# A change to a kernel

A Trainium2 kernel in raw Bass for eight cores. Each change is traced through the code before it is run; then its result is given, and at the end why.

## The inputs

From the reference program:

~~~python
D_MODEL = 1024
BATCH = 4
SEQ = 4096
DEPTH = 1
MEM_LEN = 256
FOX_HEAD_DIM = 64
FOX_WIDTH = D_MODEL // 2
FOX_HEADS = FOX_WIDTH // FOX_HEAD_DIM
HGRN_KDIM = 128
HGRN_VDIM = 128
HGRN_WIDTH = D_MODEL - FOX_WIDTH
HGRN_HEADS = HGRN_WIDTH // HGRN_VDIM
IN_COLS = 3 * FOX_WIDTH + FOX_HEADS + 4 * HGRN_WIDTH
XATTN_HEADS = 4
XATTN_HEAD_DIM = D_MODEL // XATTN_HEADS
D_FF = 2816
CONV_WIDTH = 3
Q_BLOCK = 128
HGRN_CHUNK = 64
LN_EPS = 1e-5
RMS_EPS = 1e-6
ALPHA = (2.0 * DEPTH) ** 0.25
BETA = (8.0 * DEPTH) ** -0.25
def setup_inputs(seed: int = 0) -> dict:
    key = jax.random.key(seed)
    ks = jax.random.split(key, 24)
    f32 = jnp.float32
    nrm = lambda k, shp, s: jax.random.normal(k, shp, f32) * s
    d_is = D_MODEL ** -0.5
    col_scale = jnp.concatenate([
        jnp.ones((2 * FOX_WIDTH,), f32), jnp.full((FOX_WIDTH,), BETA, f32),
        jnp.ones((FOX_HEADS + 2 * HGRN_WIDTH,), f32), jnp.full((HGRN_WIDTH,), BETA, f32),
        jnp.ones((HGRN_WIDTH,), f32)])
    kv_scale = jnp.concatenate([jnp.ones((D_MODEL,), f32), jnp.full((D_MODEL,), BETA, f32)])
    return {
        'x': nrm(ks[0], (BATCH, SEQ, D_MODEL), 1.0),
        'mem': nrm(ks[1], (BATCH, MEM_LEN, D_MODEL), 1.0),
        'w_in': nrm(ks[2], (DEPTH, D_MODEL, IN_COLS), d_is) * col_scale,
        'b_fox_f': jax.random.uniform(ks[3], (DEPTH, FOX_HEADS), f32, 1.0, 4.0),
        'hgrn_lb_logits': nrm(ks[4], (DEPTH + 1, HGRN_WIDTH), 0.5),
        'hgrn_norm_g': 1.0 + nrm(ks[5], (DEPTH, HGRN_WIDTH), 0.02),
        'w_out': nrm(ks[6], (DEPTH, D_MODEL, D_MODEL), d_is * BETA),
        'ln1_g': 1.0 + nrm(ks[7], (DEPTH, D_MODEL), 0.02),
        'ln1_b': nrm(ks[8], (DEPTH, D_MODEL), 0.02),
        'xa_wq': nrm(ks[9], (DEPTH, D_MODEL, D_MODEL), d_is),
        'xa_wkv': nrm(ks[10], (DEPTH, D_MODEL, 2 * D_MODEL), d_is) * kv_scale,
        'xa_wo': nrm(ks[11], (DEPTH, D_MODEL, D_MODEL), d_is * BETA),
        'ln2_g': 1.0 + nrm(ks[12], (DEPTH, D_MODEL), 0.02),
        'ln2_b': nrm(ks[13], (DEPTH, D_MODEL), 0.02),
        'ffn_w_up': nrm(ks[14], (DEPTH, D_MODEL, 2 * D_FF), d_is),
        'ffn_conv_w': nrm(ks[15], (DEPTH, CONV_WIDTH, 2 * D_FF), CONV_WIDTH ** -0.5),
        'ffn_conv_b': nrm(ks[16], (DEPTH, 2 * D_FF), 0.02),
        'ffn_w_down': nrm(ks[17], (DEPTH, D_FF, D_MODEL), D_FF ** -0.5 * BETA),
        'ln3_g': 1.0 + nrm(ks[18], (DEPTH, D_MODEL), 0.02),
        'ln3_b': nrm(ks[19], (DEPTH, D_MODEL), 0.02),
    }
~~~

## The kernel

This version passes the check below. Parts that the changes do not touch are left out, as marked.

~~~python
from contextlib import ExitStack
import numpy as np
import concourse.bass as bass
import concourse.mybir as mybir
from concourse.bass_utils import run_bass_kernel_spmd
F32 = mybir.dt.float32
BF16 = mybir.dt.bfloat16
AF = mybir.ActivationFunctionType
ALU = mybir.AluOpType
D = 1024
NCH = 8
TCTX = 4096
SEG = 514
TP = 4 * SEG
# ... lines 15 to 35 left out
        self.sem, self.by, self.start, self.of = sem, by, start, of
        self.n, self.at, self.known = start, {}, False
    def __call__(self, *event):
        self.n += self.by
        self.at[event] = self.n
        return self.sem, self.by
    def past(self, *event):
        return self.sem, (self.at[event] if self.known else 1)
class Ring:
    def __init__(self, banks):
        self.banks, self.n, self.left, self.of = banks, 0, {}, {}
    def next(self, drained, *event, tag=None):
        i = self.banks[self.n % len(self.banks)]
        self.n += 1
        before = self.left.get(i)
        self.left[i] = (drained, event)
        self.of[event if tag is None else (tag, *event)] = i
        return i, before
# ... lines 54 to 69 left out
def build_program():
    nc = bass.Bass("TRN2", target_bir_lowering=False)
    dt_in = lambda n, sh: nc.dram_tensor(n, sh, F32, kind="ExternalInput").ap()
# ... lines 73 to 76 left out
    memP = dt_in("memP", [128, NCH * 256])
    wslab = dt_in("wslab", [68, 128, D])
# ... lines 79 to 90 left out
    with ExitStack() as es:
        uid = [0]
        def T(n, sh, dt, stack=es):
            uid[0] += 1
            return stack.enter_context(nc.sbuf_tensor("sb%d_%s" % (uid[0], n), sh, dt))
        spare = {"engine": [], "pool": [], "sp": []}
        def signals(names, of="engine"):
            out = []
            for n in names.split():
                if spare[of]:
                    sem, start = spare[of].pop(0)
                else:
                    uid[0] += 1
                    sem, start = es.enter_context(nc.semaphore("s%d_%s" % (uid[0], n))), 0
                out.append(Signal(sem, 1 if of == "engine" else 16, start, of))
            return out
        def stage(sigs, rings, pe, act, dve, pool, sp):
            run(nc, sigs, rings, pe, act, dve, pool, sp)
            for s in sigs:
                spare[s.of].append((s.sem, s.n))
        ps = [es.enter_context(nc.psum_tensor("ps%d" % i, [128, 512], F32)) for i in range(8)]
        pb = [p.bitcast(BF16) for p in ps]
        pp = T("pp", [128, PP_N], F32)
        cst = T("cst", [128, C_N], BF16)
        ones_v = T("ones_v", [128, 128], BF16)
        ones_1 = T("ones_1", [128, 128], BF16)
        lbt = T("lbt", [128, 16], F32)
        nbf = T("nbf", [128, 1], F32)
        ident = cst[:, C_ID:C_ID + 128]
        Ah = T("Ah", [128, NCH, 8], BF16)
        A = T("A", [128, NCH, TP], BF16)
        BASE = nc.sbuf_base - NCH * TP * 2
        TOP = nc.sbuf_usable_end // 64 * 64
        SLOT = 2064 * 2
        W = nc.alloc_sbuf_tensor_at("W", [128, NCH, D], BF16, offset=TOP - 5 * SLOT)
        def mix():
            with ExitStack() as es_m:
                def at(n, sh, dt, offset):
# ... lines 129 to 143 stand in the diff
                Qh = [M("Qh%d" % i, [128, 8], BF16) for i in range(2)]
                wff = M("wff", [128, NCH, 96], BF16)
                sel = M("sel", [96, 1024], BF16)
# ... lines 147 to 168 left out
                qr = M("qr", [128, 512], F32)
# ... lines 170 to 179 left out
                sth = M("sth", [128, 2], BF16)
                osb = M("osb", [128, 512], F32)
                osq = M("osq", [128, 512], BF16)
# ... lines 183 to 205 stand in the diff
                    return 8 * (n % 4) + 8
                STEPS = [(n, s) for n in range(16) for s in range(n_steps(n))]
                FIRST = {n: t for t, (n, s) in reversed(list(enumerate(STEPS)))}
# ... lines 209 to 212 left out
                def do(t, *phase):
                    plan.setdefault(t, []).append(phase)
                def fill(t, hold, *phase):
                    while True:
                        free = [b for b in busy if all(t + hold <= t0 or t >= t1 for t0, t1 in busy[b])]
                        if free:
                            b = min(free, key=lambda b: max([t1 for t0, t1 in busy[b] if t1 <= t], default=-100))
                            busy[b].append((t, t + hold))
                            bank_of[phase] = b
                            do(t, *phase)
                            return t
                        t += 1
                gates_at, f_end, drain, lg_at = {}, {}, {}, {}
                for n in range(16):
# ... lines 227 to 238 left out
                    for i, ph in enumerate(todo):
# ... lines 240 to 247 left out
                        if ph[0] == "gate":
                            gates_at[ph[1]] = t
                            do(t + 2, "scan", ph[1])
                            do(t + 3, "split", ph[1])
                            if ph[1] % 2:
                                do(t + 4, "own", ph[1])
                        elif ph == ("turn", b):
                            do(t + 2, "wq", j)
                        elif ph == ("f", n, 0):
                            f0_at = t
                        elif ph == ("f", n, 1):
                            f_at = t + 1
                        elif ph == ("g", n):
                            do(t + 2, "lg", n)
                            lg_at[n] = t + 2
                            if n < 15:
# ... lines 264 to 270 stand in the diff
                    if n:
                        assert bundle_end <= FIRST[n] + 1, (n, bundle_end, FIRST[n])
                    f_end[n] = f_at
                on = {}
                def put(t, *phase):
                    on[phase] = t
                    do(t, *phase)
                    return t
                def behind(t, *phase):
                    return max(t, on.get(phase, -100) + 1)
# ... lines 281 to 329 left out
                    t = fill(FIRST[n] + n_steps(n) + 2, 1, "ot", n)
                    do(t + 1, "ot_d", n)
                for n in range(1, 16):
                    assert drain["f", n, 0] > max(on["kd", n - 1], on["ktl", n - 1]), (n, drain["f", n, 0], on["kd", n - 1], on["ktl", n - 1])
                    assert drain["qr", n] > on["qe", n - 1], (n, drain["qr", n], on["qe", n - 1])
                    if n > 1:
                        assert drain["vi", n, 0, 0] > max(on["o", n - 2], on["ho", n - 2])
                        assert drain["g", n] > on["mixed", n - 2] and lg_at[n] > on["comb", n - 2]
                    assert on["comb", n] > lg_at[n] and on["qt", n] > drain["qr", n], n
                for p in range(4):
                    t = FIRST[4 * p + 3] + 6
                    do(t - 2, "mh", p)
                    t = fill(t, 1, "hs", p)
                    do(t, "hs_o", p)
                    do(t + 1, "hs_d", p)
                    do(t + 2, "hx", p)
                    t = fill(t + 4, 1, "hv", p)
# ... lines 347 to 355 stand in the diff
                def bank(*phase):
                    return ps[bank_of[phase]]
                left = {}
                def take(e, phase, drained, *event):
                    b = bank_of[phase]
                    before = left.get(b)
                    left[b] = (drained, event)
                    if before:
                        e.wait_ge(*before[0].past(*before[1]))
                    return ps[b]
                def go(e, phases, t):
                    for ph in plan.get(t, ()):
                        if ph[0] in phases:
                            phases[ph[0]](e, *ph[1:])
# ... lines 370 to 372 left out
                def pool_load(e, n, k):
                    e.wait_ge(*(g_ps.past(n - 1) if k else f_ps.past(n - 1, 0)))
                    e.dma_start(out=flat(xb[k]), in_=xP[2 * (n % 4) + k]).then_inc(*x_in[k](n))
                def pool_load_p(e, p):
                    if p >= 2:
                        e.wait_ge(*proj_ps.past("vi", 4 * (p - 2) + 3, 1, 1))
# ... lines 379 to 384 stand in the diff
                def pool_mh(e, p):
                    if p == 0:
                        e.wait_ge(*ckd.past(6))
# ... lines 388 to 398 left out
                def pool_keys(e, n):
# ... lines 400 to 409 left out
                def pool_states(e, n, k):
                    a, b = ((1, 5), (5, 9), (9, 10))[k]
                    e.wait_ge(*state.past(n, (3, 7, 8)[k]))
                    if k == 0 and n:
                        e.wait_ge(*o_ps.past(n - 1))
                        e.wait_ge(*ho_ps.past(n - 1))
                    e.tensor_copy(out=Sbf[:, a:b, :], in_=Sal[:, a:b, :]).then_inc(*state_b(n, k))
                def pool_mixed(e, n):
                    p, j = n // 4, n % 4
                    e.wait_ge(*gained.past(n))
                    e.tensor_tensor(out=A[:, 4 + p, SEG * j + 2:SEG * j + SEG], in0=osb[:], in1=gf[n % 2][:],
                                    op=ALU.mult).then_inc(*mixed(n))
                def pool(e):
                    e.dma_start(out=flat(wff), in_=wffP).then_inc(*wff_in())
                    e.dma_start(out=flat(xb[0]), in_=xP[0]).then_inc(*x_in[0](0))
                    e.dma_start(out=flat(WA[0]), in_=winA[0]).then_inc(*wa_in[0](0))
                    e.dma_start(out=flat(WB[0]), in_=winB[0]).then_inc(*wb_in[0](0))
                    e.dma_start(out=cst[:], in_=cst_d).then_inc(*cst_in())
                    e.dma_start(out=flat(xb[1]), in_=xP[1]).then_inc(*x_in[1](0))
                    e.dma_start(out=flat(xh), in_=xhP).then_inc(*xh_in())
# ... lines 430 to 436 stand in the diff
                    e.wait_ge(*w_out_in.past())
                def pe_scores(e, t):
                    n, s = STEPS[t]
# ... lines 440 to 447 left out
                    if p == 0 and s == 8 * j + 4:
                        e.wait_ge(*split.past("F2", j))
                        if j == 0:
                            e.wait_ge(*sel_in.past())
                    i = [0, 0]
                    for x in range(2):
                        i[x], before = sring.next(p_exp, t, x)
                        if before:
                            e.wait_ge(*before[0].past(*before[1]))
                    for x in range(2):
# ... lines 458 to 460 left out
                        if not diag:
                            mm.then_inc(*s_ps(t, x))
                    if diag:
                        for x in range(2):
                            h = 2 * p + x
                            e.matmul(ps[i[x]][:, 0:512 - off], sel[:, 128 * h:128 * h + 128], F2[j][:, off:512], start=False, stop=False)
                            e.matmul(ps[i[x]][:, 0:128], ident, cst[:, C_TRI:C_TRI + 128], start=False, stop=True).then_inc(*s_ps(t, x))
                def pe_values(e, t):
# ... lines 469 to 471 left out
                    first = 8 * j + 4
# ... lines 473 to 476 left out
                    if s >= 8 * j:
                        e.wait_ge(*proj.past("vi", n, (s - 8 * j) // 4, s % 4 // 2))
                    for x in range(2):
                        e.wait_ge(*p_exp.past(t, x))
# ... lines 481 to 486 left out
                        mm.then_inc(*pv(t, x))
# ... lines 488 to 524 left out
                    mm.then_inc(*proj_ps("vi", n, k, half))
# ... lines 526 to 591 left out
                    e.transpose(pb[bank_of["ht", p]][:, 0:8], Onh[:], ident[0:8, 0:8]).then_inc(*ht_ps(p))
# ... lines 593 to 634 left out
                def pe_halo_out(e, n):
                    pt = take(e, ("ho", n), hfin, "o", n)
                    e.wait_ge(*hsd.past(n))
                    e.wait_ge(*state_b.past(n, 0))
                    e.wait_ge(*qtd.past("e", n))
                    e.matmul(pt[:, 0:2], vt[n % 2][64:128, 3, :], sth[64:128, :], start=True, stop=False)
                    e.matmul(pt[:, 0:2], Sbf[:, 1, :], qe[:, 0:2], start=False, stop=True).then_inc(*ho_ps(n))
                def pe_out(e, n):
                    pt = take(e, ("o", n), o_sb, n)
                    e.wait_ge(*scd.past(n))
                    e.wait_ge(*state_b.past(n, 2))
# ... lines 646 to 651 left out
                                      stop=True, skip_group_check=True)
                    mm.then_inc(*o_ps(n))
                def pe_squares(e, n):
# ... lines 655 to 660 stand in the diff
                def pe(e):
                    left.clear()
                    phases = {"gate": pe_gate, "turn": pe_decays_turned, "k": pe_key, "vi": pe_value, "f": pe_forget, "q": pe_query,
# ... lines 664 to 670 stand in the diff
                        go(e, phases, t)
                        if 0 <= t < len(STEPS):
                            pe_values(e, t)
                def act_exps(e, t):
# ... lines 675 to 679 left out
                    for x in range(2):
                        no = 2 * t + x
                        if no >= NPT:
                            e.wait_ge(*pv.past((no - NPT) // 2, (no - NPT) % 2))
                        e.wait_ge(*s_ps.past(t, x))
                        e.activation(out=PT[no % NPT][:, 0:512 - off], in_=ps[sring.of.get((t, x), 0)][:, 0:512 - off], func=AF.Exp,
                                     scale=0.125, bias=Bk[j][:, kt, 2 * p + x:2 * p + x + 1]).then_inc(*p_exp(t, x))
# ... lines 687 to 714 left out
                def act_ends(e, n):
                    e.wait_ge(*cumd.past(n))
                    if n >= 2:
                        e.wait_ge(*state.past(n - 2, 9))
# ... lines 719 to 743 left out
                    e.activation(out=kdT[:].rearrange("p t n -> p (t n)"), in_=pb[bank_of["T", n]][:, :], func=AF.Copy).then_inc(*kdT_sb(n))
# ... lines 745 to 771 left out
                def act(e):
                    e.wait_ge(*pp_in.past())
                    e.activation(out=lbt[:, 8:16], in_=pp[:, PP_LBL:PP_LBL + 8], func=AF.Exp).then_inc(*lbexp())
                    phases = {"gate_d": act_gate, "wq": act_wq, "s1": act_s1, "s2": act_s2, "s3": act_s3, "s4": act_s4, "ends": act_ends,
# ... lines 776 to 868 left out
                    e.tensor_copy(out=vt[n % 2][:, t:t + 2, :], in_=src[:, :, 1, :]).then_inc(*proj("vi", n, k, half))
# ... lines 870 to 885 left out
                    e.tensor_copy(out=qr[:], in_=bank("qr", n)[:, :]).then_inc(*q_sb(n))
# ... lines 887 to 972 left out
                        e.tensor_tensor(out=sth[64:128, :], in0=bank("st", n, 2)[64:128, 256:258], in1=cst[64:128, C_HH:C_HH + 2],
                                        op=ALU.mult).then_inc(*hsd(n))
# ... lines 975 to 977 left out
                    e.tensor_copy(out=oh[:, p, 2 * j:2 * j + 2], in_=bank("ho", n)[:, 0:2]).then_inc(*hfin("o", n))
# ... lines 979 to 988 left out
                def dve_gain(e, n):
                    h = n // 4
                    e.wait_ge(*eu.past(n))
                    e.wait_ge(*o_sq.past(n))
                    e.scalar_tensor_tensor(out=osb[:], in0=osb[:], scalar=pp[:, PP_NG + h:PP_NG + h + 1], in1=lm[:], op0=ALU.mult,
                                           op1=ALU.mult).then_inc(*gained(n))
                def dve_scale(e, n):
                    p, j = n // 4, n % 4
                    for x in range(2):
                        if p == 0 and x == 0:
                            e.wait_ge(*wqd.past(j))
                        e.wait_ge(*pv.past(FIRST[n] + 8 * j + 3, x))
# ... lines 1001 to 1003 left out
                def dve_norm(e, n):
                    for x in range(2):
                        e.wait_ge(*pv.past(FIRST[n] + n_steps(n) - 1, x))
# ... lines 1007 to 1017 left out
                def dve_out_turned(e, n):
                    p, j = n // 4, n % 4
                    e.wait_ge(*ot_ps.past(n))
                    e.tensor_copy(out=A[:, p, SEG * j + 2:SEG * j + SEG], in_=pb[bank_of["ot", n]][:, 0:512]).then_inc(*ot_sb(n))
                def dve_halo_scores(e, p):
                    e.wait_ge(*mh_d.past(p, 1))
                    e.wait_ge(*hs_ps.past(p, 1))
                    e.scalar_tensor_tensor(out=Mh[:], in0=bank("hs", p)[:, 0:448].rearrange("p (x k q) -> p x k q", x=2, q=8), scalar=0.125,
                                           in1=Mh[:], op0=ALU.mult, op1=ALU.add).then_inc(*sh_d(p))
                def dve_halo_norm(e, p):
                    o = bank("hv", p)[0:8, 0:130].rearrange("p (x n) -> p x n", x=2)
                    e.wait_ge(*hv_ps.past(p))
# ... lines 1030 to 1034 left out
                    e.reciprocal(out=rch[:], in_=rch[:]).then_inc(*hnorm("inv", p))
                    e.wait_ge(*hnorm.past("inv", p))
                    e.tensor_tensor(out=Onh[:].rearrange("p (x n) -> p x n", x=2), in0=o[:, :, 0:64],
                                    in1=rch[:].unsqueeze(2).broadcast_to([8, 2, 64]), op=ALU.mult).then_inc(*hnorm("o", p))
# ... lines 1039 to 1044 stand in the diff
                    e.wait_ge(*hfin_a.past("l"))
                    e.wait_ge(*hfin_a.past("lg"))
                    e.scalar_tensor_tensor(out=qh[:], in0=qh[:], scalar=-0.5, in1=lh[:], op0=ALU.mult, op1=ALU.subtract).then_inc(*comb("h"))
                    e.tensor_tensor(out=oh[:], in0=oh[:], in1=gh[:], op=ALU.mult).then_inc(*hfin("g"))
                    e.wait_ge(*eu.past("h"))
                    e.wait_ge(*hfin.past("g"))
# ... lines 1051 to 1053 left out
                    d.then_inc(*hfin("A"))
                def dve(e):
# ... lines 1056 to 1073 left out
                    e.wait_ge(*misc.past("oml"))
                    e.tensor_scalar(out=lbt[:, 8:12], in0=lbt[:, 4:8], scalar1=-1.0, scalar2=None, op0=ALU.mult).then_inc(*misc("noml"))
                    phases = {"scan": dve_cumulate, "split": dve_gate_split, "own": dve_own, "turn_d": dve_decays_turned, "k_d": dve_key,
                              "vi_d": dve_value, "q_d": dve_query, "f_d": dve_forget, "qr_d": dve_query_r, "g_d": dve_out_gate,
# ... lines 1078 to 1084 stand in the diff
                            if s == n_steps(n) - 1:
                                dve_norm(e, n)
                            if s == 8 * (n % 4) + 3:
                                dve_scale(e, n)
                        go(e, phases, t)
                stage(sg + sp_s + po_s, [sring, ring], pe, act, dve, pool, sp)
        def post(A, W):
            QB5 = [(411 * b, 411 if b < 4 else TP - 411 * 4) for b in range(5)]
# ... lines 1093 to 1099 left out
            def outs(j):
                return min(411, TP - 2 - 411 * j)
            def at(n, sh, dt, offset):
                uid[0] += 1
                return nc.alloc_sbuf_tensor_at("at%d_%s" % (uid[0], n), sh, dt, offset=offset)
            o_h = TOP - 22 * SLOT
            H = at("H", [128, NFT, SLOT // 2], BF16, o_h)
            X1 = [at("X1_%d" % t, [128, D], F32, o_h + SLOT * t) for t in range(NT)]
# ... lines 1108 to 1114 stand in the diff
            yo = [at("yo%d" % i, [128, D], F32, o_x + 4096 * (3 + i)) for i in range(2)]
            xo = [at("xo%d" % i, [128, D], F32, o_x + 4096 * (5 + i)) for i in range(2)]
            o_r = o_x + 32896
            xin = [at("xin%d" % i, [128, D], F32, o_r + 4096 * i) for i in range(2)]
            y = [at("y%d" % i, [128, D], F32, o_r + 8192 + 4096 * i) for i in range(2)]
            xb = [at("xb%d" % i, [128, D], BF16, o_r + 16384 + 2048 * i) for i in range(2)]
            QX = at("QX", [128, 2, TP], BF16, o_r)
            PX = at("PX", [128, 2, TP], BF16, o_r + 8224)
            rd = [at("rd%d" % i, [128, 412], F32, o_r + 16448 + 1664 * i) for i in range(2)]
            TA = [at("TA%d" % i, [128, 412], F32, o_r + (3328 * i if i < 2 else 8192)) for i in range(3)]
            TG = [at("TG%d" % i, [128, 412], F32, o_r + (3328 * i if i < 2 else 8192) + 1664) for i in range(3)]
            o_w = o_r + 20480
            WU = [at("WU%d" % i, [128, NCH, 128], BF16, o_w + 2048 * i) for i in range(4)]
            gb = at("gb", [128, 2, D], F32, o_w + 8192)
            junk = at("junk", [128, D], BF16, o_w + 16384)
            st = [at("st%d" % i, [128, 8], F32, o_w + 18432 + 32 * i) for i in range(2)]
# ... lines 1131 to 1150 stand in the diff
            def sp(e):
                e.dma_start(out=gb[:], in_=lnp[0:2, :].partition_broadcast(128)).then_inc(*gb_in(0))
                for t in range(NT):
                    r0, n = rows(t)
                    if t >= 2:
                        e.wait_ge(*res.past(0, t - 2, 1))
                    e.dma_start(out=xin[t % 2][0:n, :], in_=xn_d[r0:r0 + n, :]).then_inc(*x_in[t % 2](t))
                e.wait_ge(*xn.past(0, NT - 1))
                e.dma_start(out=gb[:], in_=lnp[2:4, :].partition_broadcast(128)).then_inc(*gb_in(1))
                for t in range(1, NT):
# ... lines 1161 to 1163 left out
                    e.wait_ge(*xn.past(1, t))
# ... lines 1165 to 1169 left out
                for t in range(16):
                    if t >= 3:
                        e.wait_ge(*res.past(2, t - 3, 1))
                    e.dma_start(out=xo_in[t % 3][:], in_=x2s[128 * t:128 * t + 128, :]).then_inc(*x2_in[t % 3](t))
                    if t >= 2:
                        e.wait_ge(*xn.past(2, t - 2))
                        e.dma_start(out=out[128 * (t - 2):128 * (t - 1), :], in_=xo[t % 2][:]).then_inc(*out_s[t % 2](t - 2))
                for t in range(14, 16):
                    e.wait_ge(*xn.past(2, t))
                    e.dma_start(out=out[128 * t:128 * (t + 1), :], in_=xo[t % 2][:]).then_inc(*out_s[t % 2](t))
# ... lines 1180 to 1196 stand in the diff
                            for br in range(2):
                                n = 24 + 2 * (i + 1) + br
                                wait_slab_used(e, n - 4)
                                e.dma_start(out=WU[n % 4][:].rearrange("p c n -> p (c n)"),
                                            in_=wslab[n]).then_inc(*slab_in[n % 4](n))
                        if j == 2:
                            e.wait_ge(*y_ps.past(1, NT - 1, 1))
                            e.dma_start(out=WD[:, i, :], in_=w_down[128 * i:128 * (i + 1), :]).then_inc(*wd_in(i))
                        m = outs(j)
                        k = (5 * i + j) % 3
                        if j == 0:
                            if 1 <= i < NT:
                                e.wait_ge(*x2_out[i % 4].past(i))
                            if i < NT:
                                e.wait_ge(*cast.past(1, i))
                            elif i < 21:
                                e.wait_ge(*y_ps.past(1, NT - 1, 1))
                            else:
                                e.wait_ge(*s_ps.past(3, 1, 4))
                        e.wait_ge(*conv0.past(i, j, 0))
# ... lines 1217 to 1236 stand in the diff
                    if before:
                        e.wait_ge(*before[0].past(*before[1]))
                    n = rows(t)[1] if ln < 2 else 128
                    for c in range(nk):
# ... lines 1241 to 1245 left out
                        mm = e.matmul(ps[i][0:n, :], lhsT, wgt[:, c, half * 512:(half + 1) * 512],
                                      start=(c == 0), stop=(c == nk - 1))
                    mm.then_inc(*y_ps(ln, t, half))
            def pe_turn(e, ln, t):
                r0, n = rows(t)
                if t >= 2:
                    e.wait_ge(*xt.past(ln, t - 2))
                e.wait_ge(*cast.past(ln, t))
                for c in range(NCH):
                    mm = e.transpose(turned[t % 2][:, c * 128:c * 128 + n], xb[t % 2][0:n, c * 128:(c + 1) * 128], ident[0:n, 0:n])
                mm.then_inc(*t_ps(ln, t))
            def pe_q(e, h, dc, b):
                n = 16 + 2 * h + dc
                c0, w = QB5[b]
                e.wait_ge(*slab_in[n % 4].past(n))
                i, before = ring.next(q_sb, h, dc, b, tag="q")
                if before:
                    e.wait_ge(*before[0].past(*before[1]))
                if h == 0:
                    e.wait_ge(*xt.past(0, last_tile(c0 + w - 1)))
                for c in range(NCH):
                    mm = e.matmul(ps[i][:, 0:w], WU[n % 4][:, c, :], XT[:, c, c0:c0 + w], start=(c == 0), stop=(c == NCH - 1))
                mm.then_inc(*q_ps(h, dc, b))
            def pe_scores(e, h):
                for b, (c0, w) in enumerate(QB5):
                    e.wait_ge(*q_sb.past(h, 1, b))
                    for mt in range(2):
                        i, before = ring.next(p_exp, h, mt, b, tag="s")
                        if before:
                            e.wait_ge(*before[0].past(*before[1]))
# ... lines 1276 to 1278 left out
                        mm.then_inc(*s_ps(h, mt, b))
            def pe_values(e, h):
                for b, (c0, w) in enumerate(QB5):
                    e.wait_ge(*p_exp.past(h, 1, b))
                    i, before = ring.next(d_inv, "ln", h, b, tag="d")
                    if before:
                        e.wait_ge(*before[0].past(*before[1]))
                    for mt in range(2):
                        mm = e.matmul(ps[i][:, 0:w], ones_1[:], PX[:, mt, c0:c0 + w], start=(mt == 0), stop=(mt == 1))
                    mm.then_inc(*d_ps(h, b))
                    for dv in range(2):
                        i, before = ring.next(o_sb, h, b, dv, tag="o")
                        if before:
                            e.wait_ge(*before[0].past(*before[1]))
# ... lines 1293 to 1295 left out
                        mm.then_inc(*o_ps(h, b, dv))
            def pe_up(e, i, j):
                w = outs(j) + 2
                if i == 0:
                    e.wait_ge(*xt.past(1, last_tile(411 * j + w - 1)))
                for br in range(2):
                    n = 24 + 2 * i + br
                    if j == 0:
                        e.wait_ge(*slab_in[n % 4].past(n))
                    k, before = ring.next(conv0, i, j, br, tag="u")
                    if before:
                        e.wait_ge(*before[0].past(*before[1]))
                    for c in range(NCH):
                        mm = e.matmul(ps[k][:, 0:w], WU[n % 4][:, c, :], XT[:, c, 411 * j:411 * j + w], start=(c == 0),
                                      stop=(c == NCH - 1))
                    mm.then_inc(*u_ps(i, j, br))
            def pe(e):
                for t in range(NT):
# ... lines 1314 to 1330 stand in the diff
                        for dc, b in q_order:
                            pe_q(e, h + 1, dc, b)
                    pe_values(e, h)
                    if h < 3:
                        pe_scores(e, h + 1)
                e.wait_ge(*wo_in.past())
                for t in range(NT):
                    if t:
                        e.wait_ge(*o_sb.past(3, min(4, (cols(t).stop - 1) // 411), 1))
                    else:
                        e.wait_ge(*o_sb.past("halo"))
# ... lines 1342 to 1349 left out
                e.wait_ge(*wd_in.past(NFT - 1))
# ... lines 1351 to 1355 left out
            def act_stat(e, ln, t):
# ... lines 1357 to 1359 left out
                e.wait_ge(*nmean.past(ln, t))
                if (ln, t) != (0, 0):
                    e.wait_ge(*stat.past("rs", ln, t - 1) if t else stat.past("rs", ln - 1, 15 if ln == 3 else NT - 1))
                e.activation(out=junk[0:n, :], in_=yb[0:n, :], func=AF.Square, bias=s[0:n, 2:3],
                             accum_out=s[0:n, 3:4]).then_inc(*stat("sq", ln, t))
                e.wait_ge(*stat.past("sq", ln, t))
                e.activation(out=s[0:n, 4:5], in_=s[0:n, 3:4], func=AF.Ln, bias=LN_EPS, scale=1.0 / D).then_inc(*stat("ln", ln, t))
                e.wait_ge(*stat.past("ln", ln, t))
                e.activation(out=s[0:n, 5:6], in_=s[0:n, 4:5], func=AF.Exp, scale=-0.5).then_inc(*stat("rs", ln, t))
            def act_cast(e, ln, t):
                n = rows(t)[1]
                if t >= 2:
                    e.wait_ge(*t_ps.past(ln, t - 2))
                e.wait_ge(*xn.past(ln, t))
                e.activation(out=xb[t % 2][0:n, :], in_=X1[t][0:n, :], func=AF.Copy).then_inc(*cast(ln, t))
            def act_turned(e, ln, t):
                n = rows(t)[1]
                e.wait_ge(*t_ps.past(ln, t))
                src = turned[t % 2][:].rearrange("p (c n) -> p c n", n=128)[:, :, 0:n]
                if t:
                    e.activation(out=XT[:, :, cols(t)], in_=src, func=AF.Copy).then_inc(*xt(ln, t))
# ... lines 1381 to 1384 left out
                else:
                    e.activation(out=XT[:, :, 0:2], in_=src[:, :, 0:2], func=AF.Copy)
                e.activation(out=dst[:, :, 1:4, 0:2], in_=src[:, :, 2:8].rearrange("p c (j q) -> p c j q", q=2),
                             func=AF.Copy).then_inc(*xt(ln, t))
            def act_norm(e, ln):
                for t in range(NT):
                    act_stat(e, ln, t)
                    if t >= 1:
# ... lines 1393 to 1411 stand in the diff
                        e.wait_ge(*s_ps.past(h, mt, b))
                        if h:
                            e.wait_ge(*o_ps.past(h - 1, b, 1))
                        e.activation(out=PX[:, mt, c0:c0 + w], in_=ps[ring.of.get(("s", h, mt, b), 0)][:, 0:w], func=AF.Exp,
                                     scale=1.0 / 16.0).then_inc(*p_exp(h, mt, b))
            def act_denominators(e, h):
                for b, (c0, w) in enumerate(QB5):
                    k = 5 * h + b
                    e.wait_ge(*d_ps.past(h, b))
                    if k >= 2:
                        e.wait_ge(*o_sb.past((k - 2) // 5, (k - 2) % 5, 1))
                    e.activation(out=rd[k % 2][:, 0:w], in_=ps[ring.of.get(("d", "ln", h, b), 0)][:, 0:w],
                                 func=AF.Ln).then_inc(*d_inv("ln", h, b))
                    e.wait_ge(*d_inv.past("ln", h, b))
                    e.activation(out=rd[k % 2][:, 0:w], in_=rd[k % 2][:, 0:w], func=AF.Exp, scale=-1.0).then_inc(*d_inv("exp", h, b))
            def act_tap(e, i, j, br):
# ... lines 1428 to 1432 left out
                elif j == 2:
                    e.wait_ge(*gmul.past(1, NT - 1))
# ... lines 1435 to 1560 left out
def _host_inputs(x, mem, w_in, b_fox_f, hgrn_lb_logits, hgrn_norm_g, w_out, ln1_g, ln1_b, xa_wq, xa_wkv, xa_wo,
# ... lines 1562 to 1598 left out
    wslab = np.concatenate([slabs(f(xa_wkv)[0]), slabs(f(xa_wq)[0]), up])
# ... lines 1600 to 1605 left out
    for core in range(8):
# ... lines 1607 to 1609 left out
        xh = xc[qpos]
        xn = np.concatenate([xh] + [xc[1024 * j + 512:1024 * j + 1024] for j in range(4)])
# ... lines 1612 to 1620 left out
def kernel(**inputs):
    in_maps = _host_inputs(**inputs)
    nc = build_program()
    res = run_bass_kernel_spmd(nc, in_maps, core_ids=list(range(8)))
# ... lines 1625 to 1631 left out
~~~

## The check

Each version is built for the chip and then run in the instruction-level simulator with its race detector on. The run must end, and the outputs must be finite and agree with the reference within bounds. A version can fail by a data race, a semaphore race, a deadlock, NaN or inf, wrong values, a read of memory that it has not written, or a refusal by the build. The simulator fills memory that was never written with NaN and refuses most reads of bytes that still belong to an earlier tile.

## Change 1, to the kernel above

~~~diff
--- before.py
+++ after.py
@@ -129,15 +129,17 @@
                     uid[0] += 1
                     return nc.alloc_sbuf_tensor_at("at%d_%s" % (uid[0], n), sh, dt, offset=(offset + 31) // 32 * 32)
                 M = lambda n, sh, dt: T(n, sh, dt, es_m)
+                def flat(t):
+                    return t[:].rearrange("p c n -> p (c n)")
                 xb = [at("xb%d" % i, [128, NCH, 512], BF16, TOP - 5 * SLOT + 8192 * i) for i in range(2)]
                 cs = [at("cs%d" % i, [96, 512], F32, BASE + 3 * TP * 2 + 2048 * i) for i in range(2)]
                 spt = at("spt", [96, 512], F32, BASE + 7 * TP * 2)
                 rest = at("rest", [96, 512], F32, BASE + 7 * TP * 2 + 2048)
                 F = [at("F%d" % i, [96, 512], BF16, BASE + 6 * TP * 2 + 1024 * i) for i in range(2)]
                 G = at("G", [96, 512], BF16, BASE + 6 * TP * 2 + 2048)
-                xh = M("xh", [128, NCH, 8], BF16)
                 WA = [M("WA%d" % i, [128, NCH, 384], BF16) for i in range(2)]
                 WB = [M("WB%d" % i, [128, NCH, 512], BF16) for i in range(2)]
+                xh = M("xh", [128, NCH, 8], BF16)
                 KT = [M("KT%d" % i, [128, TCTX], BF16) for i in range(2)]
                 V1 = [M("V1_%d" % i, [128, 32, 2, 65], BF16) for i in range(2)]
                 QT = [M("QT%d" % i, [128, 512], BF16) for i in range(2)]
@@ -183,23 +185,29 @@
                 lm = M("lm", [128, 512], F32)
                 qh, gh, oh, lh = [M(n, [128, 4, 8], F32) for n in ("qh", "gh", "oh", "lh")]
                 ohq = M("ohq", [128, 4, 8], BF16)
+                free = [KT[0][:], V1[0][:].rearrange("p k x n -> p (k x n)"), flat(WA[0])[:, 2048:], flat(WB[0])[:, 2048:]]
+                memb = flat(WB[0])[:, 0:2048].rearrange("p (c n) -> p c n", n=256)
+                mslab = [f[:, 1024 * i:1024 * i + 1024] for f, m in zip(free, (4, 4, 1, 2)) for i in range(m)]
+                KmT = at("KmT", [128, NCH, 256], BF16, TOP - SLOT)
+                Vm = at("Vm", [128, 2, D], BF16, BASE + NCH * TP * 2)
                 assert nc.sbuf_base <= TOP - 5 * SLOT, nc.sbuf_base - TOP + 5 * SLOT
                 sg = signals("lbexp misc init gate_ps gate_exp gate_log cums split t_ps ckd bkd wqd proj_ps proj s_ps p_exp pv scaled "
                              "rcp normed ot_ps ot_sb mh_d hs_ps sh_d ph_exp hv_ps hnorm ht_ps h_sb f_ps zed sig kfac cumd ends tails "
                              "tail_e kdec mids e_neg e_mid e_cum q_ps q_sb qtd ktld g_ps g_sb lgd kt_ps kdT_sb sc_ps scd st_ps "
-                             "state state_b hsd ho_ps o_ps o_sb o_sq ss_ps ssl comb eu gained mixed hfin hfin_a hp_ps hp_sb")
+                             "state state_b hsd ho_ps o_ps o_sb o_sq ss_ps ssl comb eu gained mixed hfin hfin_a hp_ps hp_sb m_ps m_sb")
                 (lbexp, misc, init, gate_ps, gate_exp, gate_log, cums, split, t_ps, ckd, bkd, wqd, proj_ps, proj, s_ps, p_exp, pv, scaled,
                  rcp, normed, ot_ps, ot_sb, mh_d, hs_ps, sh_d, ph_exp, hv_ps, hnorm, ht_ps, h_sb, f_ps, zed, sig, kfac, cumd, ends, tails,
                  tail_e, kdec, mids, e_neg, e_mid, e_cum, q_ps, q_sb, qtd, ktld, g_ps, g_sb, lgd, kt_ps, kdT_sb, sc_ps, scd, st_ps, state,
-                 state_b, hsd, ho_ps, o_ps, o_sb, o_sq, ss_ps, ssl, comb, eu, gained, mixed, hfin, hfin_a, hp_ps, hp_sb) = sg
+                 state_b, hsd, ho_ps, o_ps, o_sb, o_sq, ss_ps, ssl, comb, eu, gained, mixed, hfin, hfin_a, hp_ps, hp_sb,
+                 m_ps, m_sb) = sg
                 sp_s = signals("pp_in hmask_in", "sp")
                 pp_in, hmask_in = sp_s
-                po_s = signals("cst_in x_in0 x_in1 xh_in wa_in0 wa_in1 wb_in0 wb_in1 wff_in sel_in w_out_in", "pool")
+                po_s = signals("cst_in x_in0 x_in1 xh_in wa_in0 wa_in1 wb_in0 wb_in1 wff_in sel_in w_out_in "
+                               "m_in0 m_in1 m_in2 m_in3 m_in4 m_in5 m_in6 m_in7", "pool")
                 cst_in, x_in, xh_in, wa_in, wb_in, wff_in, sel_in, w_out_in = (po_s[0], po_s[1:3], po_s[3], po_s[4:6], po_s[6:8], po_s[8],
                                                                                po_s[9], po_s[10])
+                m_in = po_s[11:19]
                 sring, ring = Ring([0, 1, 2, 3]), Ring([])
-                def flat(t):
-                    return t[:].rearrange("p c n -> p (c n)")
                 def chunks(t):
                     return t.rearrange("p (c s) -> p c s", s=64)
                 def n_steps(n):
@@ -264,7 +272,7 @@
                                 do(f0_at + 1, "load", n + 1, 0)
                                 do(t + 1, "load", n + 1, 1)
                             else:
-                                do(t + 1, "load_w")
+                                do(t + 9, "load_w")
                             if j == 0 and p < 3:
                                 do(t + 14, "load_p", p + 1)
                     bundle_end = t + 1
@@ -347,9 +355,18 @@
                     do(t + 1, "hv_d", p)
                     t = fill(t + 2, 1, "ht", p)
                     do(t + 1, "ht_d", p)
+                for k in range(3):
+                    do(FIRST[13] + 4 + 8 * k, "load_m", (0, 4, 8)[k], (4, 8, 11)[k])
+                t = FIRST[15]
+                for k in range(8):
+                    t = fill(t, 1, "m", k)
+                    do(t + 1, "m_d", k)
+                    if k < 3:
+                        do(t + 1, "load_m", 11 + 2 * k, min(13 + 2 * k, 16))
+                    t += 2
                 t = max(plan) + 1
                 do(t, "fin")
-                FILLS = ("gate", "turn", "k", "vi", "q", "f", "hp", "qr", "g", "T", "sc", "st", "o", "ss", "ot", "hs", "hv", "ht", "ho")
+                FILLS = ("gate", "turn", "k", "vi", "q", "f", "hp", "qr", "g", "T", "sc", "st", "o", "ss", "ot", "hs", "hv", "ht", "ho", "m")
                 for t in plan:
                     plan[t] = sorted(plan[t], key=lambda ph: 2 if ph[0] in ("st_o", "hs_o") else 1 if ph[0] in FILLS else 0)
                 TICKS = range(min(plan), max(plan) + 1)
@@ -379,6 +396,16 @@
                         e.wait_ge(*g_ps.past(4 * (p - 2) + 3))
                     e.dma_start(out=flat(WA[p % 2]), in_=winA[p]).then_inc(*wa_in[p % 2](p))
                     e.dma_start(out=flat(WB[p % 2]), in_=winB[p]).then_inc(*wb_in[p % 2](p))
+                def pool_load_m(e, first, end):
+                    if first == 0:
+                        e.wait_ge(*g_ps.past(11))
+                        e.wait_ge(*pv.past(FIRST[12] - 1, 1))
+                        e.wait_ge(*hv_ps.past(2))
+                        e.dma_start(out=memb.rearrange("p c n -> p (c n)"), in_=memP).then_inc(*m_in[0]("mem"))
+                    for n in range(first, end):
+                        if n >= 11 and n % 2:
+                            e.wait_ge(*m_ps.past((n - 11) // 2))
+                        e.dma_start(out=mslab[n % 11], in_=wslab[n]).then_inc(*m_in[n // 2](n))
                 def pool_load_w(e):
                     e.wait_ge(*g_ps.past(15))
                     e.dma_start(out=flat(W), in_=w_outP).then_inc(*w_out_in())
@@ -430,7 +457,7 @@
                     e.dma_start(out=sel[:], in_=selP).then_inc(*sel_in())
                     for i in range(2):
                         e.memset(V1[i][:, :, :, 64:65], 1.0).then_inc(*init(i))
-                    phases = {"load": pool_load, "load_p": pool_load_p, "load_w": pool_load_w, "mh": pool_mh, "kf": pool_keys,
+                    phases = {"load": pool_load, "load_p": pool_load_p, "load_m": pool_load_m, "load_w": pool_load_w, "mh": pool_mh, "kf": pool_keys,
                               "kd": pool_keys_decayed, "sb": pool_states, "mixed": pool_mixed}
                     for t in TICKS:
                         go(e, phases, t)
@@ -655,6 +682,21 @@
                     pt = take(e, ("ss", n), ssl, n)
                     e.wait_ge(*o_sq.past(n))
                     e.matmul(pt[:, :], ones_v[:], osq[:]).then_inc(*ss_ps(n))
+                def pe_memory(e, k):
+                    pt = take(e, ("m", k), m_sb, k)
+                    e.wait_ge(*m_in[k].past(2 * k + 1))
+                    for i in range(2):
+                        w = mslab[(2 * k + i) % 11].rearrange("p (c n) -> p c n", n=128)
+                        if k < 4:
+                            for c in range(NCH):
+                                mm = e.matmul(pt[:, 256 * i:256 * i + 256], w[:, c, :], memb[:, c, :], start=(c == 0),
+                                              stop=(c == NCH - 1))
+                        else:
+                            for m in range(2):
+                                for c in range(NCH):
+                                    mm = e.matmul(pt[:, 256 * m + 128 * i:256 * m + 128 * i + 128], memb[:, c, 128 * m:128 * m + 128],
+                                                  w[:, c, :], start=(c == 0), stop=(c == NCH - 1))
+                    mm.then_inc(*m_ps(k))
                 def pe_final(e):
                     e.wait_ge(*hfin.past("q"))
                     e.matmul(ps[0][:, 0:32], ones_v[:], ohq[:].rearrange("p h q -> p (h q)")).then_inc(*ss_ps("h"))
@@ -664,7 +706,7 @@
                               "qr": pe_query_r, "g": pe_out_gate, "hp": pe_halo_projections, "ot": pe_out_turned, "hs": pe_halo_scores,
                               "hs_o": pe_halo_scores_odd, "hv": pe_halo_values, "ht": pe_halo_turned, "T": pe_keys_turned,
                               "sc": pe_chunk_scores, "st": pe_sums, "st_o": pe_sums_odd, "ho": pe_halo_out, "o": pe_out,
-                              "ss": pe_squares, "fin": pe_final}
+                              "ss": pe_squares, "m": pe_memory, "fin": pe_final}
                     for t in TICKS:
                         if 0 <= t + 1 < len(STEPS):
                             pe_scores(e, t + 1)
@@ -1039,6 +1081,14 @@
                 def dve_halo_turned(e, p):
                     e.wait_ge(*ht_ps.past(p))
                     e.tensor_copy(out=Ah[:, p, :], in_=pb[bank_of["ht", p]][:, 0:8]).then_inc(*h_sb(p))
+                def dve_memory(e, k):
+                    e.wait_ge(*m_ps.past(k))
+                    if k < 4:
+                        e.tensor_copy(out=KmT[:, 2 * k:2 * k + 2, :],
+                                      in_=bank("m", k)[:, :].rearrange("p (i n) -> p i n", i=2)).then_inc(*m_sb(k))
+                    else:
+                        e.tensor_copy(out=Vm[:, :, 256 * (k - 4):256 * (k - 3)],
+                                      in_=bank("m", k)[:, :].rearrange("p (m n) -> p m n", m=2)).then_inc(*m_sb(k))
                 def dve_final(e):
                     e.wait_ge(*hfin.past("o", 15))
                     e.tensor_tensor(out=ohq[:], in0=oh[:], in1=oh[:], op=ALU.mult).then_inc(*hfin("q"))
@@ -1078,7 +1128,8 @@
                               "hp_d": dve_halo_projections, "sum": dve_sum, "tails": dve_tails, "mids": dve_mids, "ktl": dve_ktl,
                               "qt": dve_qt, "qe": dve_qe, "sc_d": dve_chunk_scores, "st_d": dve_states, "ho_d": dve_halo_out,
                               "o_d": dve_out, "comb": dve_combine, "gain": dve_gain, "ot_d": dve_out_turned, "hs_d": dve_halo_scores,
-                              "hv_d": dve_halo_norm, "ht_d": dve_halo_turned, "fin": dve_final}
+                              "hv_d": dve_halo_norm, "ht_d": dve_halo_turned, "m_d": dve_memory,
+                              "fin": dve_final}
                     for t in TICKS:
                         if 0 < t <= len(STEPS):
                             n, s = STEPS[t - 1]
@@ -1108,7 +1159,6 @@
             KmT = at("KmT", [128, NCH, 256], BF16, o_h + SLOT * 21)
             WD = at("WD", [128, NFT, D], BF16, BASE)
             Vm = at("Vm", [128, 2, D], BF16, BASE + 32896)
-            memb = at("memb", [128, NCH, 256], BF16, BASE + 32896 + 4096)
             o_x = BASE + 45056
             XT = at("XT", [128, NCH, TP], BF16, o_x)
             xo_in = [at("xo_in%d" % i, [128, D], F32, o_x + 4096 * i) for i in range(3)]
@@ -1131,20 +1181,18 @@
             assert o_w + 18496 <= o_h
             ident = cst[:, C_ID:C_ID + 128]
             turned = [pb[6], pb[7]]
-            sg = signals("m_ps m_sb y_ps res nmean gmul xn stat cast t_ps xt q_ps q_sb s_ps p_exp d_ps d_inv o_ps o_sb "
+            sg = signals("y_ps res nmean gmul xn stat cast t_ps xt q_ps q_sb s_ps p_exp d_ps d_inv o_ps o_sb "
                          "u_ps tap conv1 conv0 silu gated")
-            (m_ps, m_sb, y_ps, res, nmean, gmul, xn, stat, cast, t_ps, xt, q_ps, q_sb, s_ps, p_exp, d_ps, d_inv, o_ps, o_sb,
+            (y_ps, res, nmean, gmul, xn, stat, cast, t_ps, xt, q_ps, q_sb, s_ps, p_exp, d_ps, d_inv, o_ps, o_sb,
              u_ps, tap, conv1, conv0, silu, gated) = sg
             sp_s = signals("x_in0 x_in1 x2_out0 x2_out1 x2_out2 x2_out3 gb_in xo_in0 xo_in1 xo_in2 out0 out1", "sp")
             x_in, x2_out, gb_in, x2_in, out_s = sp_s[0:2], sp_s[2:6], sp_s[6], sp_s[7:10], sp_s[10:12]
-            po_s = signals("mem_in wo_in slab0 slab1 slab2 slab3 wd_in", "pool")
-            mem_in, wo_in, slab_in, wd_in = po_s[0], po_s[1], po_s[2:6], po_s[6]
+            po_s = signals("wo_in slab0 slab1 slab2 slab3 wd_in", "pool")
+            wo_in, slab_in, wd_in = po_s[0], po_s[1:5], po_s[5]
             ring = Ring([0, 1, 2, 3, 4, 5])
             q_order = [(dc, b) for dc in range(2) for b in range(4)] + [(0, 4), (1, 4)]
             def wait_slab_used(e, n):
-                if n < 16:
-                    e.wait_ge(*m_ps.past(n))
-                elif n < 24:
+                if n < 24:
                     e.wait_ge(*q_ps.past((n - 16) // 2, n % 2, 4))
                 else:
                     e.wait_ge(*u_ps.past((n - 24) // 2, 4, n % 2))
@@ -1180,17 +1228,13 @@
                 for t in range(14, 16):
                     e.wait_ge(*out_s[t % 2].past(t))
             def pool(e):
-                e.dma_start(out=memb[:].rearrange("p c n -> p (c n)"), in_=memP).then_inc(*mem_in())
-                for n in range(24):
-                    if n >= 4:
+                for n in range(16, 28):
+                    if n >= 20:
                         wait_slab_used(e, n - 4)
                     e.dma_start(out=WU[n % 4][:].rearrange("p c n -> p (c n)"), in_=wslab[n]).then_inc(*slab_in[n % 4](n))
-                    if n == 16:
+                    if n == 19:
                         e.wait_ge(*y_ps.past(0, NT - 1, 1))
                         e.dma_start(out=W[:].rearrange("p c n -> p (c n)"), in_=woP).then_inc(*wo_in())
-                for n in range(24, 28):
-                    wait_slab_used(e, n - 4)
-                    e.dma_start(out=WU[n % 4][:].rearrange("p c n -> p (c n)"), in_=wslab[n]).then_inc(*slab_in[n % 4](n))
                 for i in range(NFT):
                     for j in range(5):
                         if j == 0 and i >= 1 and i + 1 < NFT:
@@ -1217,20 +1261,6 @@
                         e.wait_ge(*silu.past(i, j))
                         e.tensor_tensor(out=H[:, i, 411 * j:411 * j + m], in0=TG[k][:, 0:m], in1=TA[k][:, 0:m],
                                         op=ALU.mult).then_inc(*gated(i, j))
-            def pe_memory(e, n):
-                e.wait_ge(*slab_in[n % 4].past(n))
-                i, before = ring.next(m_sb, n)
-                if before:
-                    e.wait_ge(*before[0].past(*before[1]))
-                if n < 8:
-                    for c in range(NCH):
-                        mm = e.matmul(ps[i][:, 0:256], WU[n % 4][:, c, :], memb[:, c, :], start=(c == 0), stop=(c == NCH - 1))
-                else:
-                    for mt in range(2):
-                        for c in range(NCH):
-                            mm = e.matmul(ps[i][:, mt * 128:(mt + 1) * 128], memb[:, c, mt * 128:(mt + 1) * 128],
-                                          WU[n % 4][:, c, :], start=(c == 0), stop=(c == NCH - 1))
-                mm.then_inc(*m_ps(n))
             def pe_rows(e, ln, t, nk, src, wgt):
                 for half in range(2):
                     i, before = ring.next(res, ln, t, half, tag="y")
@@ -1314,17 +1344,12 @@
                     pe_rows(e, 0, t, NCH, A, W)
                     if t >= 2:
                         pe_turn(e, 0, t - 2)
-                    if t == 0:
-                        e.wait_ge(*mem_in.past())
-                    if t < 16:
-                        pe_memory(e, t)
                 for k, (dc, b) in enumerate(q_order):
                     pe_q(e, 0, dc, b)
                     if k == 1:
                         pe_turn(e, 0, NT - 2)
                     if k == 4:
                         pe_turn(e, 0, NT - 1)
-                e.wait_ge(*m_sb.past(15))
                 pe_scores(e, 0)
                 for h in range(4):
                     if h < 3:
@@ -1393,19 +1418,9 @@
                         act_cast(e, ln, t - 1)
                     if t >= 2:
                         act_turned(e, ln, t - 2)
-                    if ln == 0 and 1 <= t < 17:
-                        act_memory(e, t - 1)
                 act_cast(e, ln, NT - 1)
                 act_turned(e, ln, NT - 2)
                 act_turned(e, ln, NT - 1)
-            def act_memory(e, n):
-                i = ring.of.get((n,), 0)
-                e.wait_ge(*m_ps.past(n))
-                if n < 8:
-                    e.activation(out=KmT[:, n, :], in_=ps[i][:, 0:256], func=AF.Copy).then_inc(*m_sb(n))
-                else:
-                    e.activation(out=Vm[:, :, (n - 8) * 128:(n - 7) * 128],
-                                 in_=ps[i][:, 0:256].rearrange("p (m n) -> p m n", m=2), func=AF.Copy).then_inc(*m_sb(n))
             def act_scores(e, h):
                 for b, (c0, w) in enumerate(QB5):
                     for mt in range(2):
~~~

### Trace

1. Hunks in order.
- `flat` moves up, and `xh` is now allocated after `WA`, `WB`.
- New views `free`, `memb`, `mslab`, and new tensors `KmT`, `Vm` in `mix`. New signals `m_ps`, `m_sb`, `m_in0..7`.
- `load_w` moves from `t + 1` to `t + 9`. New phases `load_m`, `m`, `m_d`, and "m" joins `FILLS`.
- New `pool_load_m`, `pe_memory`, `dve_memory`.
- In `post`: `memb`, the memory signals, `pe_memory`, `act_memory` and their waits go. The pool slab loop becomes 16..27, and `W` reloads at n == 19.

2. Addresses of the results. `BASE + NCH * TP * 2` is BASE + 8·2056·2 = BASE + 32896, the end of `A`. `M` allocations start there, and with `xh` moved the first is `WA[0]`, 8·384·2 = 6144 bytes. `Vm` takes 4096 of them, elements 0..2047 of the flat row. `KmT` lies at TOP − 4128 for 4096 bytes. `xb` and `W` span TOP − 20640 to TOP − 4256. 4128 is 129·32, so the rounding in `at` moves nothing. `post` places `Vm` at BASE + 32896 and `KmT` at TOP − 22·SLOT + 21·SLOT = TOP − SLOT. The addresses agree across the stages.

3. Slab slots. KT[0] holds 4096 elements (4 slots), V1[0] 32·2·65 = 4160 (4 slots), WA[0] beyond 2048 leaves 1024 (1), WB[0] beyond 2048 leaves 2048 (2). The `(4, 4, 1, 2)` matches, 11 slots. `memb` is WB[0] elements 0..2047. None of these meets `Vm`.

4. Are those buffers dead when first overwritten? They serve even pairs, last p = 2, n = 8..11. `load_m` at FIRST[13] + 4 waits `g_ps.past(11)`, `pv.past(FIRST[12] - 1, 1)`, `hv_ps.past(2)`. The builder's assert puts each bundle's end by FIRST[n] + 1, so the weight reads for n = 11 precede the PE's last value matmul of n = 11. Matmuls start and complete in program order, as the Trainium skill's TensorE page states. KT[0] scores feed `p_exp`, then `pv`; halo reads end at `hv_ps(2)`. The DVE writes of V1[0] are waited for by `pe_values` through `proj`. Pair 3 uses index 1. Dead, then.

5. Load semaphores. m_in[0] receives "mem", slab 0, slab 1: 16, 32, 48. `m_in[k].past(2 * k + 1)` is 48 for k = 0, otherwise 32. The Trainium skill's DMA page warns that DMAs sharing a semaphore can fill each other's partial counts. Here every wait asks for the sum of all DMAs on that semaphore, so no partial set satisfies it. `memb` for k ≥ 1 is covered by the PE's earlier wait at 48.

6. Slot reuse. Slab 11 goes to slot 0 after `m_ps.past(0)`, and slab 12 to slot 1, also from k = 0. Slab 13 waits m_ps(1) for slot 2, 14 takes slot 3 under it, and 15 waits m_ps(2) for slot 4, whose reader is slab 4, k = 2. Calls are (11,13), (13,15), (15,16). Loaded exactly once, in order.

7. Can this cycle? Groups 0..10 are issued at FIRST[13] + 4, + 12, + 20, and FIRST[15] = FIRST[13] + 16 + 24 = + 40, where "m" begins. Slab 11 is needed by m(5), at least 15 ticks after m(0); its load stands one tick after m(0). Each Pool wait is on an earlier PE tick. hv(2) starts near FIRST[11] + 10, long before. No cycle.

8. PSUM. `fill(t, 1, "m", k)` reserves a bank, and `take` waits for the previous drain; the next taker waits `m_sb`. Could a later `start` hurt an earlier group? Groups in the bank run one after another: for k < 4, columns 0..255 finish before 256..511 begin; for k ≥ 4, columns 256m + 128i. The flag clears bits, not data, so finished sums stay. The drain waits `m_ps(k)`, after the last matmul.

9. Values. k < 4: lhsT is slab 2k + i, rhs `memb[:, c, :]`, and the copy puts 256 columns at `KmT[:, 2k + i]`. k ≥ 4: column 256m + 128i + c lands at Vm[m, 256(k − 4) + 128i + c], which equals the old (n − 8)·128 + c. Layout preserved. VectorE reads fp32 PSUM and writes bf16 SBUF, which is legal. The loads cast fp32 to bf16 on the Pool queue, where casts belong.

10. `load_w` at `t + 9` still waits `g_ps.past(15)` before overwriting `xb`. It stays inside TICKS, and `pool` waits `w_out_in` afterwards. Semaphores: 74 engine in `mix`, 19 pool and up to 12 sp, below the 256 on the core, of which some are reserved.

11. `post` pool. n = 16..19 fill four slots without a wait, valid because nothing in this stage used WU before. n = 20 waits q_ps(0, 0, 4), and n = 24 waits q_ps(2, 0, 4). At n = 19 the y_ps(0, last) wait needs only the PE's first rows, which need no slab. Slabs 16..19 are issued first, so `pe_q` for h = 0 and 1 is fed.

12. The removed `m_sb.past(15)`: who writes `KmT` and `Vm` before `pe_scores` and `pe_values`? The DVE in `mix`, before its own "fin" phase; `stage` ends one `run` before the next begins. The body of `run` is left out. The bytes are written through `mix`'s handles and read through new handles at the same address. If the simulator tied written bytes to a handle, this would be an unwritten read; the printed lines use fixed addresses and the Trainium skill does not say otherwise. The suspicion stays open but weak.

13. Are those bytes kept in `post`? XT starts at BASE + 45056, `WD` overwrites `Vm` only after y_ps(1, NT − 1, 1), X1 uses slots 0..16, `W` 17 to 20, and H row 21 waits `s_ps.past(3, 1, 4)`. They survive until read.

14. Leftovers. Removing the memory calls of `ring` only shifts bank choice, since each user waits `before`. Unprinted lines could still name `m_sb` in `post`; nothing printed does.

15. Weighing: no fault is found. The riskiest access is the slab and `memb` load over KT[0], V1[0], WA[0], WB[0], closed by `e.wait_ge(*pv.past(FIRST[12] - 1, 1))` with `hv_ps.past(2)`. The remaining doubt is the reading of `KmT` and `Vm` under a second name. The version is expected to pass.

Verdict before the run: it passes the check (chance of passing: 77 in 100).

### Result

The version read memory that it had not written, or went out of bounds.

~~~text
RuntimeError: Attempt to read data for sbuf tensor at214_KmT_14294 (id: 125) accessed memory that's potentially conflicting with
  - at99_KmT_53 (line 130, 
~~~

## Trying a fix

Step 12 raised this suspicion: the bytes written through `at99_KmT_53`, the `KmT` of `mix`, are read through `at214_KmT_14294`, the `KmT` of `post`. The message is cut after `line 130`. `Vm` has the same slip. One handle each beside `W` must serve both stages.

~~~diff
--- before.py
+++ after.py
@@ -124,4 +124,6 @@
         SLOT = 2064 * 2
         W = nc.alloc_sbuf_tensor_at("W", [128, NCH, D], BF16, offset=TOP - 5 * SLOT)
+        KmT = nc.alloc_sbuf_tensor_at("KmT", [128, NCH, 256], BF16, offset=TOP - SLOT)
+        Vm = nc.alloc_sbuf_tensor_at("Vm", [128, 2, D], BF16, offset=BASE + NCH * TP * 2)
         def mix():
             with ExitStack() as es_m:
@@ -189,6 +191,4 @@
                 memb = flat(WB[0])[:, 0:2048].rearrange("p (c n) -> p c n", n=256)
                 mslab = [f[:, 1024 * i:1024 * i + 1024] for f, m in zip(free, (4, 4, 1, 2)) for i in range(m)]
-                KmT = at("KmT", [128, NCH, 256], BF16, TOP - SLOT)
-                Vm = at("Vm", [128, 2, D], BF16, BASE + NCH * TP * 2)
                 assert nc.sbuf_base <= TOP - 5 * SLOT, nc.sbuf_base - TOP + 5 * SLOT
                 sg = signals("lbexp misc init gate_ps gate_exp gate_log cums split t_ps ckd bkd wqd proj_ps proj s_ps p_exp pv scaled "
@@ -1157,7 +1157,5 @@
             H = at("H", [128, NFT, SLOT // 2], BF16, o_h)
             X1 = [at("X1_%d" % t, [128, D], F32, o_h + SLOT * t) for t in range(NT)]
-            KmT = at("KmT", [128, NCH, 256], BF16, o_h + SLOT * 21)
             WD = at("WD", [128, NFT, D], BF16, BASE)
-            Vm = at("Vm", [128, 2, D], BF16, BASE + 32896)
             o_x = BASE + 45056
             XT = at("XT", [128, NCH, TP], BF16, o_x)
~~~

Both stages now name the same two tensors, as they already do with `W`, which `mix` loads over `xb` and `post` reads. The addresses and the space total stay the same. The main risk is `Vm`: it lies over `WA[0]`, which is released when `mix` ends, and its read comes after the `KmT` read that stopped the run. A fault hidden there, or in lines left out, would only show now. Passing is more likely than not. Chance of passing: 85 in 100.

The patched version passed the check.

The pass confirms the cause: with one allocation per buffer, both are read without refusal. `Vm` was never tried alone, so its mending is not proven needed. Every address, dtype and shape is unchanged, so the program does the same work as before and only the check is quiet; nothing is given up, and the printed lines show no third buffer of this kind. The patched version was not run on a chip.

## Why change 1 failed

The deciding rule is the one stated in the check: the simulator refuses most reads of bytes that still belong to an earlier tile, and the read of `KmT` here is one of them. Each `at` call makes a new tensor, and sharing an address does not transfer ownership. Before the change, `post` allocated both buffers once, and `act_memory` wrote through the handle that was later read. On a chip an operand is a start address, as the Trainium skill's SBUF page says, so the read would fetch the bytes that `dve_memory` wrote (not run on a chip).

The trace in hindsight. Step 12 went wrong. It reached the right place, "read through new handles at the same address", and then left it as "open but weak", on the ground that "the printed lines use fixed addresses". The rule was printed in the check: the simulator "refuses most reads of bytes that still belong to an earlier tile". After the removal of `act_memory`, nothing printed writes the second handle.

Step 2 is right about the addresses, but equal addresses do not settle which tensor the bytes belong to. Step 15 named the slab load as the riskiest access, though its own remaining doubt was the fault.

Step 7's spacing is wrong: the loop adds `t += 2` after each `fill`, so m(5) comes at least 10 ticks after m(0), not 15. Its conclusion holds all the same, since the load of slab 11 stands one tick after m(0), and the patched version ran to its end.

To carry over. When a change moves a write or a read of a fixed-address buffer, check that the read goes through the tensor object that last wrote those bytes, because this simulator refuses most reads through a second allocation even where address, shape and dtype agree.
